# A change to a kernel

A Trainium2 kernel in raw Bass. Each change is traced through the code before it is run; then its result is given, and at the end why.

## The inputs

From the reference program:

~~~python
D_MODEL = 1024
BATCH = 1
SEQ = 512
DEPTH = 2
N_MIXERS = 3
BLOCK = 128
ROPE_THETA = 500000.0
ROPE_FRAC = 4
EPS = 1e-6
NEG_INF = -1e30
A_HEADS = 8
A_QK_DIM = 128
A_ROPE_DIM = A_QK_DIM // ROPE_FRAC
A_NOPE_DIM = A_QK_DIM - A_ROPE_DIM
A_V_DIM = 128
A_KV_RANK = 256
IDX_HEADS = 16
IDX_DIM = 64
TOPK_MAX = 256
B_HEADS = 16
B_KV_HEADS = 4
B_HEAD_DIM = 64
B_WINDOW = 128
C_HEADS = 8
C_HEAD_DIM = 128
C_BRANCHES = ((128, 1), (512, 4), (2048, 16))
MEM_LEN = 256
MEM_HEADS = 4
MEM_HEAD_DIM = 64
MEM_WIDTH = MEM_HEADS * MEM_HEAD_DIM
D_FF = 2816
CONV_WIDTH = 3
MIX_WIDTH = 1024
OUT_IN = MIX_WIDTH + MEM_WIDTH
A_SPLITS = (A_HEADS * A_QK_DIM, A_KV_RANK, A_ROPE_DIM, IDX_HEADS * IDX_DIM, IDX_DIM, IDX_HEADS, MEM_WIDTH)
B_SPLITS = (B_HEADS * B_HEAD_DIM, B_KV_HEADS * B_HEAD_DIM, B_KV_HEADS * B_HEAD_DIM, MEM_WIDTH)
C_SPLITS = (C_HEADS * C_HEAD_DIM, C_HEADS * C_HEAD_DIM, C_HEADS * C_HEAD_DIM, MEM_WIDTH)
N_A = len(range(0, DEPTH, N_MIXERS))
EXPAND = 2
def setup_inputs(seed=0):
    out = dict(first_inputs(seed))
    for name, value in second_inputs(seed + 1).items():
        if name != "x":
            out[name + "_2"] = value
    return out
def setup_inputs(seed=0):
    import zlib
    import numpy as np
    out = dict(_drawn_inputs(seed))
    spreads = {}
    factors = {'g_mem': 8.0,
     'a_kv_norm': 6.797,
     'b_sinks': 5.94,
     'f_conv_b': 2.875,
     'a_norm_2': 5.295,
     'kv_norm_2': 64.0,
     'cmp_pos_k_2': 58.858,
     'cmp_pos_v_2': 30.176,
     'b_norm_2': 64.0,
     'final_norm_2': 29.799,
     'g_ffn': 3.87}
    for name, (base, spread) in spreads.items():
        noise = np.random.default_rng([zlib.crc32(name.encode()), seed]).standard_normal(out[name].shape)
        drawn = base * np.exp(spread * noise) if base else spread * noise
        out[name] = __import__('jax').numpy.asarray(drawn.astype(out[name].dtype))
    for name, factor in factors.items():
        out[name] = (out[name] * factor).astype(out[name].dtype)
    return out
~~~

## The kernel

This version passes the check below. Parts that the changes do not touch are left out, as marked.

~~~python
import concourse.bass as bass
from concourse import mybir
from contextlib import ExitStack
P = 128
S = 512
D = 1024
DT = D // P
NB = S // P
CB = 8
CW = CB * P
MEM = 256
FT = 2816 // P
CT = 2048 // P
DOWN_CHUNKS = -(-FT // CB)
OT = 10
OUT_CHUNKS = DT * OT // CB
EPS = 1e-6
# ... lines 18 to 30 left out
CH, NCHUNKS = {}, 0
for _name, _count in STAGES:
    CH[_name] = NCHUNKS
# ... lines 34 to 38 left out
TL, _t = {}, 0
for _name, _count in TILES:
    TL[_name] = _t
# ... lines 42 to 48 left out
NORMS = [("amix", 8), ("mem", 8), ("ckv", 2), ("affn", 8), ("bmix", 8), ("bffn", 8), ("conv", 8), ("final1", 8),
# ... lines 50 to 53 left out
BEHIND = {"amix": None, "affn": "aout", "bmix": "down0", "bffn": "bout", "final1": "down1", "kv2": "cout",
          "final2": "nout"}
STATS = [name for name, _ in NORMS if name != "q2"]
SUMMED = [name for name in STATS if name != "conv"]
QUEUE = [name for name in SUMMED if name not in BEHIND]
SQBASE = {name: sum(dict(NORMS)[n] for n in SUMMED[:k]) for k, name in enumerate(SUMMED)}
# ... lines 60 to 66 stand in the diff
TN, _t = {}, 0
for _name, _count in TURNS:
# ... lines 69 to 75 left out
        self.name, self.tiles, self.chunks, self.dv, self.scale = name, tiles, chunks, dv, scale
# ... lines 77 to 105 left out
    for name, tiles, units, branches, chunks, dv, dim, out0 in (
            ("aq", 8, [(0, b) for b in range(NB)], ["topk"], 2, 128, 128, 0),
            ("amem", 2, pair, ["mem"], 1, 64, 64, 8), ("bq", 8, pair, ["band"], 1, 64, 64, 0),
            ("bmem", 2, pair, ["mem"], 1, 64, 64, 8), ("nq", 8, pair, ["cmp", "slc", "win"], 1, 64, 64, 0)):
# ... lines 110 to 118 left out
VC, NVEC = {}, 0
for _name, _count in VECS:
    VC[_name] = NVEC
# ... lines 122 to 124 left out
CC, NCONST = {}, 0
# ... lines 126 to 130 left out
class At:
    def __init__(self, base, i=0, per=0):
        assert per % 2 == 0
        self.v = base + i * per if per else base
        self.par = base % 2
        self.half = base // 2 + i * (per // 2) if per else base // 2
        self.args = (base, i, per)
    def __add__(self, k):
        return At(self.args[0] + k, *self.args[1:])
class Links:
    def __init__(self, eng, sem):
        self.eng, self.sem, self.n, self.shift = eng, sem, 0, 0
    def mark(self, instruction):
        self.n += 1
        instruction.then_inc(self.sem, 1)
# ... lines 146 to 150 left out
    def begin(self, i, per):
        self.shift, self.at = i * per, self.n
    def end(self, per, trips):
        assert self.n - self.at == per, (self.n - self.at, per)
        self.n, self.shift = self.at + per * trips, 0
def build(nc, wstream, xin, memin, posin, vecin, cstin, tab2in, out):
    f32, f32r, i32 = mybir.dt.float32, mybir.dt.float32r, mybir.dt.int32
    ALU, ACT = mybir.AluOpType, mybir.ActivationFunctionType
    ds = bass.ds
    place = [-(-nc.sbuf_base // 32) * 32]
    def put(name, cols, dt=f32, at=None):
        if at is None:
            at, place[0] = place[0], place[0] + -(-4 * cols // 32) * 32
            assert place[0] <= nc.sbuf_top, (name, place[0] - nc.sbuf_top)
        return nc.alloc_sbuf_tensor_at(name, [P, cols], dt, offset=at)
    xT = put("xT", DT * S)
# ... lines 167 to 180 stand in the diff
    mem_k1, mem_v1 = put("mem_k1", 4 * MEM, at=mem1), put("mem_v1", 2 * MEM, at=mem1 + 4 * KB)
    sc0 = place[0]
    place[0] += 30 * KB
    s_sb, p_sb, pT = put("s_sb", 2 * S, at=sc0), put("p_sb", 2 * S, at=sc0 + 4 * KB), put("pT", 2 * S, at=sc0 + 8 * KB)
    o_sb, qraw, rtmp = put("o_sb", S, at=sc0 + 12 * KB), put("qraw", S, at=sc0 + 14 * KB), put("rtmp", S, at=sc0 + 16 * KB)
    qs, qn = put("qs", 2 * S, at=sc0 + 18 * KB), put("qn", 2 * S, at=sc0 + 22 * KB)
# ... lines 187 to 198 stand in the diff
    kvf = put("kvf", 2 * S, at=sc0 + 24 * KB)
# ... lines 200 to 207 stand in the diff
    a_k, a_v = put("a_k", 2 * S, at=g0 + 20 * KB), put("a_v", 2 * S, at=g0 + 24 * KB)
    c_hi, c_lo = put("c_hi", 2 * S, f32r, at=g0 + 28 * KB), put("c_lo", 2 * S, f32r, at=g0 + 32 * KB)
# ... lines 210 to 223 left out
    gate = put("gate", NB * 48, at=g1 + 34 * KB)
# ... lines 225 to 228 left out
    fac_f = put("fac_f", S, at=sc0 + 24 * KB)
    fac = {"amix": put("fac_a", S, at=g1 + 42 * KB), "affn": fac_f, "bmix": put("fac_b", S, at=g1 + 40 * KB), "bffn": fac_f,
           "conv": fac_f, "kv2": put("fac_n", S, at=g1 + 16 * KB)}
    tab_a, tab_b = put("tab_a", 2 * S, at=g0 + 16 * KB), put("tab_b", 2 * S, at=g1 + 36 * KB)
    mem_k, mem_v = [mem_k0, mem_k1], [mem_v0, mem_v1]
    ident = cst[:, CC["ident"]:CC["ident"] + P]
# ... lines 235 to 241 stand in the diff
        return C("causal", (NB - 1 - b) * P, (b + 1) * P)
    def ST(k, par):
        return stats[:, 2 * k + par:2 * k + par + 1]
# ... lines 245 to 247 left out
    with ExitStack() as ctx:
# ... lines 249 to 253 left out
        ps = [bank("ps0"), bank("ps1")]
        pt = [bank("pt0"), bank("pt1")]
        po = [bank("po0"), bank("po1")]
        px = po[1]
        ld = {n: sem(f"loaded_{n}") for n in ("mem", "vec", "cst", "pos", "tab2")}
# ... lines 259 to 266 left out
        sq_ready, sq_used = sem("sq_ready"), sem("sq_used")
        var_ready, rs_ready = sem("var_ready"), sem("rs_ready")
        factor_ready = sem("factor_ready")
        fac_ready, tab_ready, fac2_ready = sem("fac_ready"), sem("tab_ready"), sem("fac2_ready")
        conv_ready, x_scaled = sem("conv_ready"), sem("x_scaled")
        kv_scaled, silu_ready, rck_ready, folded = (
            sem("kv_scaled"), sem("silu_ready"), sem("rck_ready"), sem("folded"))
        gsq_ready, gsum_ready, g_used = sem("gsq_ready"), sem("gsum_ready"), sem("g_used")
        r12_ready = sem("r12_ready")
        rest_summed, rest_used = sem("rest_summed"), sem("rest_used")
# ... lines 277 to 288 left out
        act_ready, g_hi_ready, g_ready = sem("act_ready"), sem("g_hi_ready"), sem("g_ready")
# ... lines 290 to 328 left out
        NORM = {
# ... lines 330 to 335 left out
        HIDDEN = [po[0], ps[0]]
        def sum_banks(name):
            return (*ps, *po) if name == "ckv" else (*ps, *pt)
# ... lines 339 to 344 left out
        def sl(start, n):
            return slice(start, start + n) if isinstance(start, int) else ds(start, n)
        def attention_tiles(eng, ph, tile, links=None, per=0):
# ... lines 348 to 434 left out
            def split_lo(c):
                pool.wait_ge(hi_ready, c.v + 1)
                pool.wait_ge(lo_ready, c.v + 2)
                here = slice(c.par * CW, (c.par + 1) * CW)
                nc.gpsimd.tensor_tensor(w_lo[:, here], raw[:, here], w_hi[:, here].bitcast(f32),
                                        ALU.subtract).then_inc(lo_ready, 1)
# ... lines 441 to 503 left out
        def _(act):
            act.sem_inc(sq_used, 2)
            def split_hi(c):
                if isinstance(c.v, int) and c.v >= NCHUNKS:
                    return
                act.wait_ge(chunk_loaded[c.par], c.half * 16 + 16)
                act.wait_ge(chunk_used, c.v + 1)
                nc.scalar.activation(w_hi[:, c.par * CW:(c.par + 1) * CW], raw[:, c.par * CW:(c.par + 1) * CW],
                                     ACT.Copy).then_inc(hi_ready, 1)
# ... lines 513 to 515 left out
            def squares(name, waits):
                src, n, _, _, _, _ = NORM[name]
                for m in range(dict(NORMS)[name]):
                    sem_, value = waits(m)
                    act.wait_ge(sem_, value)
                    act.wait_ge(sq_used, USED[name] + m + 1)
                    nc.scalar.activation(sq[:, (m % 2) * S:(m % 2) * S + n], src[:, m * n:(m + 1) * n],
                                         ACT.Square).then_inc(sq_ready, 1)
            def gained(name, i, j):
                _, _, gain, first, hi, _ = NORM[name]
                m = i * 2 + j
                scale = gg[:, sl(m, 1)] if name == "conv" else vec[:, sl(m + VC[gain] + first, 1)]
                settle(act)
                nc.scalar.activation(hi[:, sl(m * S, S)], xT[:, sl(m * S, S)], ACT.Copy,
# ... lines 530 to 536 stand in the diff
                for m in range(dict(NORMS)[name]):
                    s = HFBASE[name] + m
                    act.wait_ge(hf_ready, s + 1)
                    nc.scalar.activation(hi[:, m * n:(m + 1) * n], hf[:, (s % 4) * S:(s % 4) * S + n],
                                         ACT.Copy).then_inc(hhi_ready, 1)
# ... lines 542 to 548 left out
            def query(ph, i, j):
                c, t = query_at(ph, i, j)
                if ph.name != "amem":
                    act.wait_ge(roped, RP[ph.name] + max(j, 1) if isinstance(i, int) else RP[ph.name] + i * 2 + j)
# ... lines 553 to 636 left out
            def square(name, i, j):
# ... lines 638 to 641 left out
                if not isinstance(m, int) or m >= 2:
                    act.wait_ge(rest_summed, (DT - 1) * list(BEHIND).index(name) + m - 1)
                settle(act)
                nc.scalar.activation(sq[:, j * S:(j + 1) * S], xT[:, sl(m * S, S)], ACT.Square).then_inc(sq_ready, 1)
                if name == "final1":
                    if not isinstance(m, int) or m >= 2:
                        act.wait_ge(gsum_ready, m - 1)
                    settle(act)
                    nc.scalar.activation(gsq[:, j * S:(j + 1) * S], xT[:, sl(m * S, S)], ACT.Square,
                                         scale=vec[:, sl(m + VC["g_final"], 1)]).then_inc(gsq_ready, 1)
            def residual(name, per):
                stage = BEHIND[name]
# ... lines 654 to 663 left out
            def packed_residual(name):
                stage = BEHIND[name]
                for j in range(DT):
                    for c in chunks_of(j):
                        split_hi(At(CH[stage] + c + 2))
# ... lines 669 to 684 stand in the diff
                act.wait_ge(angle_ready, k + 1)
                nc.scalar.activation(tab[:, S:2 * S], ang[:, :], ACT.Sin)
                nc.scalar.activation(tab[:, 0:S], turns[:, :], ACT.Sin).then_inc(sin_ready, 1)
            act.wait_ge(ld["vec"], 16)
# ... lines 689 to 709 left out
            act.wait_ge(v_turned, TN["widx"] + 1)
# ... lines 711 to 757 left out
                        number += 1
            norm_hi("ckv")
# ... lines 760 to 766 stand in the diff
                c, t = At(CH["bfront"] + k), At(TL["bfront"] + k)
                split_hi(c + 2)
                act.wait_ge(roped, RP["bk"] + k + 1)
                take(qraw[:, :], t, c)
            for k in range(2):
                c, t = At(CH["bfront"] + 2 + k), At(TL["bfront"] + 2 + k)
                split_hi(c + 2)
                turn(t, c, TN["bv"] + k, b_v[:, :].rearrange("p (b c) -> p b c", b=NB)[:, :, k * P:(k + 1) * P],
                     bank3(TN["bv"] + k, 0, P), taken=True)
# ... lines 776 to 784 stand in the diff
                split_hi(c + 2)
                take(fa[:, :], t, c)
                split_hi(c + 3)
                split_hi(c + 4)
                act.wait_ge(pj_free[t.par], (t + 2).half + 2)
                nc.scalar.activation(fd[:, :], zr[:, :], ACT.Silu).then_inc(silu_ready, 1)
# ... lines 791 to 793 left out
                nc.scalar.activation(G_hi[:, ds(i * S, S)], fg[:, :], ACT.Copy).then_inc(g_hi_ready, 1)
# ... lines 795 to 798 left out
            def window_hi(k):
                which, part = pieces[k]
                act.wait_ge(win_summed, k + 1)
                nc.scalar.activation(win_hi[which][:, part * CW:(part + 1) * CW], win[:, part * CW:(part + 1) * CW],
                                     ACT.Copy).then_inc(win_hi_ready, 1)
# ... lines 804 to 826 left out
            for s, (kn, vn, branch) in enumerate((("nk_s", "nv_s", "slc"), ("nk_w", "nv_w", "win"))):
# ... lines 828 to 832 left out
                stage = ("nkv_s", "nkv_w")[s]
# ... lines 834 to 851 left out
            with act.Fori(0, 4) as i:
                for k in range(2):
# ... lines 854 to 857 left out
                    nc.scalar.activation(zsil[:, ds((i * 2 + k) * S, S)], kvf[:, t.par * S:(t.par + 1) * S],
                                         ACT.Silu).then_inc(silu_ready, 1)
# ... lines 860 to 862 left out
        def _(dve):
# ... lines 864 to 871 left out
            dve.sem_inc(g_ready, 1)
            dve.wait_ge(setup, 1)
            def split_lo(c):
                if isinstance(c.v, int) and c.v >= NCHUNKS:
                    return
                dve.wait_ge(hi_ready, c.v + 1)
                here = slice(c.par * CW, (c.par + 1) * CW)
                nc.vector.tensor_tensor(w_lo[:, here], raw[:, here], w_hi[:, here].bitcast(f32),
                                        ALU.subtract).then_inc(lo_ready, 1)
            def complete(c):
                dve.wait_ge(chunk_used, c.v + 3)
            def means(name):
                k = dict(NORMS)[name]
                blocks = NORM[name][1] // P
                if name in BEHIND:
                    dve.wait_ge(rest_used, list(BEHIND).index(name) + 1)
                else:
                    dve.wait_ge(sq_used, USED[name] + k + 2)
                if name == "ckv":
                    for b in range(blocks):
                        link.mark(nc.vector.tensor_scalar(vg[:, b:b + 1], sum_banks(name)[b][:, 0:1], 1.0 / (k * P), None,
                                                          ALU.mult))
                    link.catch()
                    link(nc.vector.tensor_tensor(vg[:, 0:NB], vg[:, 0:NB], rsq[:, 0:NB], ALU.mult))
                    nc.vector.tensor_scalar(v4[:, 0:NB], vg[:, 0:NB], EPS, None, ALU.add).then_inc(var_ready, 1)
                    return
                for b in range(blocks):
                    last = nc.vector.tensor_scalar(v4[:, b:b + 1], sum_banks(name)[b][:, 0:1], 1.0 / (k * P), EPS,
                                                   ALU.mult, ALU.add)
                last.then_inc(var_ready, 1)
            def norm(name):
                means(name)
                apply(name)
            def lowest(name, m, j):
                _, _, gain, first, hi, lo = NORM[name]
# ... lines 907 to 914 left out
            def have_factor(name):
                dve.wait_ge(fac_ready, SPREADS.index(name) + 1)
            def scaled(name, dst, t, n=S):
# ... lines 918 to 925 stand in the diff
                dve.wait_ge(rs_ready, n + 1)
                link(nc.vector.tensor_copy(r1[:, 0:NB], r4[:, 0:NB]))
# ... lines 928 to 936 stand in the diff
                def gains(m):
                    return V(gain, first + m)
                q = NQ[name]
                k = NORMS[q][1]
                dve.wait_ge(factor_ready, STATS.index(name) + 1)
# ... lines 942 to 993 left out
            def take_query(ph, i, j):
                c, t = query_at(ph, i, j)
                dve.wait_ge(chunk_used, c.v + 3)
                scaled("kv2", qn[:, j % 2 * S:(j % 2 + 1) * S], t)
# ... lines 998 to 1033 left out
            def scale_pass(ph, i, j, p):
                t, g = i * 2 + j, bank_of(ph, j, p)
                end = unit_of(ph, i, j, (p + 1) * ph.m - 1)
# ... lines 1037 to 1054 left out
                scaled = nc.vector.tensor_tensor(dst[:, :].rearrange("p (r c) -> p r c", r=n),
                                                 po[g][:, :].rearrange("p (r c) -> p r c", r=n),
                                                 c.unsqueeze(2).broadcast_to([P, n, ph.dv]), ALU.mult)
                scaled.then_inc(om_ready if p else o_scaled, 1)
# ... lines 1059 to 1089 left out
            LINKS = {"aq": 2 * (2 + 1), "amem": 0, "bq": 2 * (2 + 2), "bmem": 0, "nq": 2 * (2 + 6)}
            def attention(name, begun=False):
# ... lines 1092 to 1101 stand in the diff
                end = ph.tiles - 1
                scale_pass(ph, 0, end, ph.passes - 1)
                if ph.name == "nq":
                    gate_output(ph, 0, end)
                output_lo(ph, 0, end)
                if name in ("amem", "bmem", "nq"):
                    dve.wait_ge(lo_ready, POOL_CHUNKS[{"amem": "aq", "bmem": "bq", "nq": "nq"}[name]][1] + 2)
            def residual(stage, per):
                name = {"down0": "bmix", "down1": "conv", "cout": "kv2"}.get(stage)
                def two(i, last=False):
                    for j in range(2):
# ... lines 1113 to 1117 left out
                        nc.vector.tensor_tensor(here, here, pj[t.par][:, :], ALU.add).then_inc(pj_free[t.par], 1)
# ... lines 1119 to 1128 left out
            def packed_residual(stage):
                for j in range(DT):
# ... lines 1131 to 1135 left out
                    nc.vector.tensor_tensor(here, here, pj[t.par][:, :], ALU.add).then_inc(pj_free[t.par], 1)
                    dve.wait_ge(pj_free[t.par], t.half + 2)
                    dve.sem_inc(x_ready, 1)
                    lowest({"aout": "affn", "bout": "bffn"}[stage], j, j % 2)
# ... lines 1140 to 1171 stand in the diff
                if k:
                    dve.wait_ge(sin_ready, k)
# ... lines 1174 to 1182 left out
                nc.vector.tensor_scalar(turns[:, :], turns[:, :], -1.0, TWO_PI / 4, ALU.mult,
                                        ALU.add).then_inc(angle_ready, 1)
# ... lines 1185 to 1193 left out
            dve.wait_ge(ld["vec"], 16)
            nc.vector.tensor_scalar(nsink[:, :], vec[:, VC["sinks"]:VC["sinks"] + 16], -1.0, None, ALU.mult)
            nc.vector.tensor_tensor(gg[:, :], vec[:, VC["g_final"]:VC["g_final"] + DT],
                                    vec[:, VC["a_norm"]:VC["a_norm"] + DT], ALU.mult)
# ... lines 1198 to 1203 left out
            dve.wait_ge(ld["cst"], 16)
# ... lines 1205 to 1285 left out
            dve.wait_ge(rs_ready, STATS.index("ckv") + 1)
            nc.vector.tensor_tensor(rck[:, 0:NB], r4[:, 0:NB], rsa[:, 0:NB], ALU.mult).then_inc(rck_ready, 1)
# ... lines 1288 to 1302 left out
            dve.wait_ge(rs_ready, STATS.index("bmix") + 1)
# ... lines 1304 to 1307 left out
            for k in range(4):
# ... lines 1309 to 1313 left out
                else:
# ... lines 1315 to 1317 left out
                    scaled("bmix", vraw[:, :], t)
            attention("bq")
            attention("bmem")
# ... lines 1321 to 1339 stand in the diff
                    link(nc.vector.tensor_scalar(fc[:, :], fb[:, :], w[2], None, ALU.mult))
                    link(nc.vector.scalar_tensor_tensor(out=fc[:, 1:S], in0=fb[:, 0:S - 1], scalar=w[1], in1=fc[:, 1:S],
                                                        op0=ALU.mult, op1=ALU.add))
                    link(nc.vector.scalar_tensor_tensor(out=fc[:, 2:S], in0=fb[:, 0:S - 2], scalar=w[0], in1=fc[:, 2:S],
                                                        op0=ALU.mult, op1=ALU.add))
                    complete(c + 2)
# ... lines 1346 to 1353 stand in the diff
                    link(nc.vector.tensor_tensor(fe[:, :], fe[:, :], fac_f[:, :], ALU.mult))
                    split_lo(c + 5)
                    complete(c + 3)
                    dve.wait_ge(g_ready, m + (2 * FT + 1))
# ... lines 1358 to 1366 stand in the diff
            have_factor("kv2")
            def take_kv(k):
                c, t = At(CH["cmp_kv"] + k), At(TL["cmp_kv"] + k)
# ... lines 1370 to 1373 left out
                nc.vector.tensor_tensor(kvf[:, here], pj[t.par][:, :], fac["kv2"][:, :], ALU.mult).then_inc(kv_scaled, 1)
                dve.wait_ge(kv_scaled, k + 1)
                dve.sem_inc(pj_free[t.par], 1)
            def window(n):
# ... lines 1378 to 1385 left out
                nc.vector.tensor_tensor(win[:, here].rearrange("p (l g n) -> p l g n", l=CB, g=4), tokens, positions,
                                        ALU.add).then_inc(win_summed, 1)
# ... lines 1388 to 1463 left out
            with dve.Fori(0, 4) as i:
                for k in range(2):
# ... lines 1466 to 1468 left out
                    dve.wait_ge(silu_ready, i * 2 + (k + CT - 1))
# ... lines 1470 to 1474 left out
        def _(pe):
# ... lines 1476 to 1481 left out
            def product(acc, w0, cpar, x, first, last):
                col = cpar * CW + w0 * P
                passes = ((w_hi, 0), (w_hi, 1), (w_lo, 0))
                for k, (w, part) in enumerate(passes):
                    mm = nc.tensor.matmul(acc, w[:, col:col + P], x[part], start=first and k == 0, stop=last and k == 2)
# ... lines 1487 to 1491 left out
            def project(c, t, hi, lo, n=S, norm=None, some=range(CB)):
                if 0 in some:
                    arrived(c)
                    free(t)
                for k in some:
                    if norm:
                        pe.wait_ge(*normed(norm, k))
                    mm = product(pj[t.par][:, 0:n], k, c.par, (hi[:, k * n:(k + 1) * n], lo[:, k * n:(k + 1) * n]),
                                 k == 0, k == CB - 1)
                if CB - 1 in some:
                    mm.then_inc(chunk_used, 1)
            def norm(name):
                sums(name)
                spread(name)
            def sums(name):
                n, k = NORM[name][1], dict(NORMS)[name]
                if name in BEHIND:
                    number = list(BEHIND).index(name)
                    pe.wait_ge(rest_summed, (DT - 1) * (number + 1))
                    for b in range(NB):
# ... lines 1512 to 1529 stand in the diff
                if name == "ckv":
                    root = rck
                    pe.wait_ge(rck_ready, 1)
                else:
                    pe.wait_ge(rs_ready, q + 1)
# ... lines 1535 to 1549 stand in the diff
                for b in range(blocks):
                    mm = nc.tensor.transpose(pt[number % 2][0:width, b * P:(b + 1) * P], src[:, b * width:(b + 1) * width],
                                             ident)
                mm.then_inc(v_turned, 1)
# ... lines 1554 to 1556 left out
            def keys_values(i, j):
# ... lines 1558 to 1565 left out
                for b in range(NB):
                    for k in range(2):
                        col = c.par * CW + (2 + k) * P
                        here = slice(k * S + b * P, k * S + (b + 1) * P)
                        for n, (x, w) in enumerate(((c_hi, w_hi), (c_hi, w_lo), (c_lo, w_hi))):
                            mm = nc.tensor.matmul(acc[:, b * P:(b + 1) * P], x[:, here], w[:, col:col + P],
                                                  start=k == 0 and n == 0, stop=k == 1 and n == 2)
                mm.then_inc(chunk_used, 1)
# ... lines 1574 to 1654 left out
            def turn_output(ph, i, j):
                pe.wait_ge(o_scaled, pass_of(ph, i, j, ph.passes - 1) + 1)
                out_bank = po[bank_of(ph, j, ph.passes - 1)]
                for b in range(NB):
                    mm = nc.tensor.transpose(out_bank[:, b * P:(b + 1) * P], o_sb[:, b * P:(b + 1) * P], ident)
# ... lines 1660 to 1691 left out
            def down(stage, per, kt, ready, count):
                pe.wait_ge(ready, count - 2)
                def two(i):
                    for j in range(2):
                        t = At(TL[stage] + j, i, 2)
                        free(t)
                        for n in range(per):
                            c = At(CH[stage] + j * per + n, i, 2 * per)
                            arrived(c)
                            for k in range(n * CB, min(kt, (n + 1) * CB)):
# ... lines 1702 to 1704 left out
                                mm = product(pj[t.par][:, :], k % CB, c.par, (G_hi[:, here], G_lo[:, here]),
                                             k == 0, k == kt - 1)
                            mm.then_inc(chunk_used, 1)
# ... lines 1708 to 1710 left out
            def packed_down(stage):
                for j in range(DT):
                    t = At(TL[stage] + j)
                    free(t)
                    for k in range(OT):
# ... lines 1716 to 1720 left out
                        mm = product(pj[t.par][:, :], w0, c.par, (G_hi[:, here], G_lo[:, here]), k == 0, k == OT - 1)
                        if w0 == CB - 1:
# ... lines 1723 to 1729 stand in the diff
                down(f"down{l}", DOWN_CHUNKS, FT, g_ready, (l + 1) * FT + 1)
            project(At(CH["afront"]), At(TL["afront"]), h_hi, h_lo, norm="amix")
            pe.wait_ge(ld["cst"], 16)
# ... lines 1733 to 1774 left out
            attention("aq")
            attention("amem")
# ... lines 1777 to 1783 stand in the diff
                turn(t, TN["bv"] + k - 2)
            attention("bq")
            attention("bmem")
# ... lines 1787 to 1806 stand in the diff
                t = At(TL["cmp"] + which)
                free(t)
                for n in range(4):
# ... lines 1810 to 1812 left out
                    for step in range(4):
# ... lines 1814 to 1816 left out
                        for k, (x, w) in enumerate(((win_hi, w_hi), (win_hi, w_lo), (win_lo, w_hi))):
                            mm = nc.tensor.matmul(pj[t.par][:, 0:2 * P], x[which][:, here], w[:, cols],
                                                  start=l == 0 and k == 0, stop=l == 15 and k == 2)
                    mm.then_inc(chunk_used, 1)
            def turn_hidden(which):
                pe.wait_ge(hid_f, which + 1)
                for m in range(2):
                    mm = nc.tensor.transpose(HIDDEN[which][:, m * P:(m + 1) * P], hidf[which][:, m * P:(m + 1) * P], ident)
                mm.then_inc(hid_turned, 1)
# ... lines 1826 to 1837 left out
            for which in range(2):
# ... lines 1839 to 1841 left out
                for m in range(2):
                    here = slice((2 * which + m) * P, (2 * which + m + 1) * P)
                    mm = product(pj[t.par][:, 0:P], 2 * which + m, c.par, (hid_hi[:, here], hid_lo[:, here]), m == 0, m == 1)
            mm.then_inc(chunk_used, 1)
# ... lines 1846 to 1855 left out
def kernel(**inputs):
# ... lines 1857 to 1868 left out
    chunks = []
# ... lines 1870 to 1946 left out
    vec = np.concatenate([
        tiles(a["g_mix"].reshape(-1)), tiles(a["g_ffn"].reshape(-1)), tiles(a["g_mem"]), tiles(a["g_final"]),
        tiles(a["a_norm_2"][0]), tiles(a["kv_norm_2"]), tiles(a["b_norm_2"][0]), tiles(a["final_norm_2"]),
        tiles(a["a_kv_norm"][0]), tiles(a["f_conv_w"].reshape(-1)), tiles(a["f_conv_b"].reshape(-1)),
        tiles(a["a_conv_w_2"][0].reshape(-1)), np.broadcast_to(a["b_sinks"][0], (P, 16)),
        positions(a["cmp_pos_k_2"]), positions(a["cmp_pos_v_2"])], 1)
# ... lines 1953 to 1968 left out
    cst = np.concatenate([np.eye(P), np.zeros((P, S - P)), hide_later, hide_far, hide_later, *cmp,
                          (q < 64), (q >= 64), inv128, sgn128, inv64, sgn64, (q >= 31)], 1).astype(f)
# ... lines 1971 to 1986 left out
~~~

## The check

Each version is built for the chip and then run in the instruction-level simulator with its race detector on. The run must end, and the outputs must be finite and agree with the reference within bounds. A version can fail by a data race, a semaphore race, a deadlock, NaN or inf, wrong values, a read of memory that it has not written, or a refusal by the build. The simulator fills memory that was never written with NaN and refuses most reads of bytes that still belong to an earlier tile.

## Change 1, to the kernel above

~~~diff
--- before.py
+++ after.py
@@ -60,7 +60,7 @@
 USED = {name: sum(dict(NORMS)[n] for n in QUEUE[:k]) for k, name in enumerate(QUEUE)}
 SBASE = [sum(k for n, k in NORMS[:q] if n not in PLAIN) for q in range(len(NORMS) + 1)]
 HFBASE = {"mem": 0, "ckv": 8}
-SPREADS = ("amix", "affn", "bmix", "bffn", "conv", "kv2")
+SPREADS = ("amix", "affn", "bmix", "bffn", "kv2")
 RESIDUALS = {name: DT * k for k, name in enumerate(("aout", "down0", "bout", "down1", "cout", "nout"))}
 NBASE = [sum(k for n, k in NORMS[:q] if n != "final1") for q in range(len(NORMS) + 1)]
 TURNS = [("widx", 1), ("memv", 4), ("bv", 2), ("nv_s", 2), ("cmpv", 1), ("nv_w", 2), ("gates", 1)]
@@ -167,14 +167,6 @@
     h_hi, h_lo = put("h_hi", DT * S, f32r), put("h_lo", DT * S, f32r)
     raw = put("raw", 2 * CW)
     w_hi, w_lo = put("w_hi", 2 * CW, f32r), put("w_lo", 2 * CW, f32r)
-    vec, cst, ones = put("vec", NVEC), put("cst", NCONST), put("ones", P)
-    tab64 = put("tab64", 2 * S)
-    v4, r4, mhalf = put("v4", 8), put("r4", 8), put("mhalf", 8)
-    rsm, rsa, rsq, rck = put("rsm", 8), put("rsa", 8), put("rsq", 8), put("rck", 8)
-    stats = put("stats", 8)
-    lsum, esink, coef = put("lsum", 16), put("esink", 16), put("coef", 16)
-    m8 = put("m8", 24)
-    widx = put("widx", NB * 16)
     KB = 1024
     mem1 = place[0]
     place[0] += 6 * KB
@@ -187,12 +179,9 @@
     vraw, ysb = put("vraw", S, at=sc0 + 26 * KB), put("ysb", S, at=sc0 + 28 * KB)
     om = put("om", S, at=sc0 + 26 * KB)
     ktmp = put("ktmp", 2 * S, at=sc0 + 4 * KB)
-    nsink = put("nsink", 16)
-    spare = put("spare", 8)
     fa, fb, fc = put("fa", S, at=sc0), put("fb", S, at=sc0 + 2 * KB), put("fc", S, at=sc0 + 4 * KB)
     ssum = put("ssum", S, at=sc0 + 22 * KB)
     gsq, gsum = put("gsq", 2 * S, at=sc0), put("gsum", S, at=sc0 + 4 * KB)
-    gg, vg, r1, r12 = put("gg", 8), put("vg", 8), put("r1", 8), put("r12", 8)
     fd, fe, fg = put("fd", S, at=sc0 + 6 * KB), put("fe", S, at=sc0 + 8 * KB), put("fg", S, at=sc0 + 10 * KB)
     sq, hf = put("sq", 2 * S, at=sc0 + 12 * KB), put("hf", 4 * S, at=sc0 + 16 * KB)
     fr, zr, fac2 = put("fr", S, at=sc0 + 6 * KB), put("zr", S, at=sc0 + 26 * KB), put("fac2", S, at=sc0 + 28 * KB)
@@ -200,8 +189,18 @@
     g0 = place[0]
     half = FT * S * 4
     place[0] += 2 * half
-    assert place[0] <= nc.sbuf_top, place[0] - nc.sbuf_top
     g1 = g0 + half
+    tab64, ones = put("tab64", 2 * S), put("ones", P)
+    cst, vec = put("cst", NCONST), put("vec", NVEC)
+    v4, r4, mhalf = put("v4", 8), put("r4", 8), put("mhalf", 8)
+    rsm, rsa, rsq, rck = put("rsm", 8), put("rsa", 8), put("rsq", 8), put("rck", 8)
+    stats = put("stats", 8)
+    lsum, esink, coef = put("lsum", 16), put("esink", 16), put("coef", 16)
+    m8 = put("m8", 24)
+    widx = put("widx", NB * 16)
+    nsink = put("nsink", 16)
+    spare = put("spare", 8)
+    gg, vg, r1, r12 = put("gg", 8), put("vg", 8), put("r1", 8), put("r12", 8)
     G_hi, G_lo = put("G_hi", FT * S, f32r, at=g0), put("G_lo", FT * S, f32r, at=g1)
     memn_hi, memn_lo = put("memn_hi", DT * MEM, f32r, at=g0), put("memn_lo", DT * MEM, f32r, at=g0 + 8 * KB)
     memT = put("memT", DT * MEM, at=g1)
@@ -235,7 +234,8 @@
     def V(name, k=0):
         return vec[:, VC[name] + k:VC[name] + k + 1]
     def VD(name, k):
-        return vec[:, ds(k + VC[name], 1)]
+        k = k + VC[name]
+        return vec[:, k:k + 1] if isinstance(k, int) else vec[:, ds(k, 1)]
     def C(name, k=0, n=1):
         return cst[:, CC[name] + k:CC[name] + k + n]
     def causal(b):
@@ -530,7 +530,7 @@
                                      scale=scale).then_inc(hhi_ready, 1)
             def spread_factor(name):
                 act.wait_ge(factor_ready, STATS.index(name) + 1)
-                nc.scalar.activation(fac[name][:, :], (po[0] if name == "conv" else px)[:, :],
+                nc.scalar.activation(fac[name][:, :], px[:, :],
                                      ACT.Copy).then_inc(fac_ready, 1)
             def norm_hi(name):
                 _, n, _, _, hi, _ = NORM[name]
@@ -669,16 +669,21 @@
                     square(name, j // 2, j % 2)
             def feed_forward(l):
                 up, base = CH[f"up{l}"], TL[f"up{l}"]
-                nc.scalar.activation(spare[:, :], mhalf[:, :], ACT.Silu)
-                with act.Fori(0, FT) as i:
-                    split_hi(At(up + 2, i, 2))
-                    act.wait_ge(conv_ready, i + (l * FT + 1))
+                def gate(i, n):
+                    act.wait_ge(conv_ready, i + (l * FT + 1 + n))
                     nc.scalar.activation(fb[:, :], fa[:, :], ACT.Silu).then_inc(act_ready, 1)
-                    split_hi(At(up + 3, i, 2))
-                    t = At(base + 1, i, 2)
+                    split_hi(At(up + 3 + 2 * n, i, 2))
+                    t = At(base + 1 + 2 * n, i, 2)
                     act.wait_ge(pj_free[t.par], t.half + 2)
                     settle(act)
-                    nc.scalar.activation(G_hi[:, ds(i * S, S)], fc[:, :], ACT.Copy).then_inc(g_hi_ready, 1)
+                    nc.scalar.activation(G_hi[:, sl((i + n) * S, S)], fc[:, :], ACT.Copy).then_inc(g_hi_ready, 1)
+                nc.scalar.activation(spare[:, :], mhalf[:, :], ACT.Silu)
+                split_hi(At(up + 2))
+                spread_factor(("affn", "bffn")[l])
+                gate(0, 0)
+                with act.Fori(0, FT - 1) as i:
+                    split_hi(At(up + 4, i, 2))
+                    gate(i, 1)
                 residual(("bmix", "final1")[l], DOWN_CHUNKS)
             def tables(k):
                 tab = (tab64, tab128)[k]
@@ -760,7 +765,6 @@
             attention("aq")
             attention("amem")
             packed_residual("affn")
-            spread_factor("affn")
             feed_forward(0)
             spread_factor("bmix")
             for k in range(2):
@@ -776,9 +780,7 @@
             attention("bq")
             attention("bmem")
             packed_residual("bffn")
-            spread_factor("bffn")
             feed_forward(1)
-            spread_factor("conv")
             nc.scalar.activation(spare[:, :], mhalf[:, :], ACT.Silu)
             with act.Fori(0, CT) as i:
                 c, t = At(CH["conv"], i, 4), At(TL["conv"], i, 4)
@@ -918,8 +920,8 @@
                 nc.vector.tensor_tensor(dst, pj[t.par][:, 0:n], fac[name][:, 0:n], ALU.mult).then_inc(pj_free[t.par], 1)
             def two_norms():
                 n = STATS.index("conv")
+                means("final1")
                 dve.wait_ge(g_used, 1)
-                means("final1")
                 for b in range(NB):
                     link.mark(nc.vector.tensor_scalar(vg[:, b:b + 1], sum_banks("final1")[b][:, 1:2], 1.0 / D, None,
                                                       ALU.mult))
@@ -928,9 +930,13 @@
                 for k in range(2):
                     link(nc.vector.tensor_tensor(vg[:, 0:NB], vg[:, 0:NB], r1[:, 0:NB], ALU.mult))
                 nc.vector.tensor_scalar(v4[:, 0:NB], vg[:, 0:NB], EPS, None, ALU.add).then_inc(var_ready, 1)
+                split_lo(At(CH["conv"] + 2))
                 dve.wait_ge(rs_ready, n + 2)
                 nc.vector.tensor_tensor(r12[:, 0:NB], r1[:, 0:NB], r4[:, 0:NB], ALU.mult).then_inc(r12_ready, 1)
-                dve.wait_ge(factor_ready, n + 2)
+            def two_factors():
+                dve.wait_ge(factor_ready, STATS.index("conv") + 2)
+                link(nc.vector.tensor_copy(fac_f[:, :], po[0][:, :]))
+                link(nc.vector.tensor_tensor(fac2[:, :], fac_f[:, :], po[0][:, :], ALU.mult))
             def apply(name):
                 src, n, gain, first, hi, lo = NORM[name]
                 factor = px
@@ -1092,10 +1098,11 @@
                 ph = ATT[name]
                 if name == "nq":
                     dve.wait_ge(silu_ready, CT + dict(STAGES)["nz"])
-                    for j in range(2):
-                        take_query(ph, 0, j)
+                    take_query(ph, 0, 0)
                 for part in range(0 if begun else 2):
                     query(ph, 0, 0, part)
+                if name == "nq":
+                    take_query(ph, 0, 1)
                 maximum(ph, 0, 0, 0)
                 maximum(ph, 0, 0, 1)
                 attention_tiles(dve, ph, tile, link, LINKS[name])
@@ -1140,32 +1147,38 @@
                     split_lo(At(CH[stage] + chunks_of(j)[-1] + 2))
             def feed_forward(l):
                 up, base = CH[f"up{l}"], TL[f"up{l}"]
-                means(("affn", "bffn")[l])
-                have_factor(("affn", "bffn")[l])
-                with dve.Fori(0, FT) as i:
-                    link.begin(i, 3)
-                    c, t = At(up, i, 2), At(base, i, 2)
+                name = ("affn", "bffn")[l]
+                def gated(i, n):
+                    c, t = At(up + 2 * n, i, 2), At(base + 2 * n, i, 2)
                     complete(c)
-                    w = [VD("f_conv_w", i + (l * 3 + j) * FT) for j in range(3)]
-                    scaled(("affn", "bffn")[l], fr[:, :], t)
+                    w = [VD("f_conv_w", i + ((l * 3 + j) * FT + n)) for j in range(3)]
+                    scaled(name, fr[:, :], t)
                     dve.wait_ge(pj_free[t.par], t.half + 2)
-                    link(nc.vector.tensor_scalar(fa[:, :], fr[:, :], w[2], VD("f_conv_b", i + l * FT), ALU.mult, ALU.add))
+                    link(nc.vector.tensor_scalar(fa[:, :], fr[:, :], w[2], VD("f_conv_b", i + (l * FT + n)), ALU.mult, ALU.add))
                     link(nc.vector.scalar_tensor_tensor(out=fa[:, 1:S], in0=fr[:, 0:S - 1], scalar=w[1], in1=fa[:, 1:S],
                                                         op0=ALU.mult, op1=ALU.add))
                     nc.vector.scalar_tensor_tensor(out=fa[:, 2:S], in0=fr[:, 0:S - 2], scalar=w[0], in1=fa[:, 2:S],
                                                    op0=ALU.mult, op1=ALU.add).then_inc(conv_ready, 1)
-                    split_lo(c + 2)
-                    dve.wait_ge(act_ready, i + (l * FT + 1))
+                    if n:
+                        split_lo(c + 2)
+                    dve.wait_ge(act_ready, i + (l * FT + 1 + n))
                     link(nc.vector.tensor_tensor(fb[:, :], fb[:, :], fac_f[:, :], ALU.mult))
                     complete(c + 1)
-                    dve.wait_ge(g_ready, i + (l * FT + 1))
+                    dve.wait_ge(g_ready, i + (l * FT + 1 + n))
                     nc.vector.tensor_tensor(fc[:, :], fb[:, :], pj[(t + 1).par][:, :],
                                             ALU.mult).then_inc(pj_free[(t + 1).par], 1)
                     split_lo(c + 3)
-                    dve.wait_ge(g_hi_ready, i + (l * FT + 1))
-                    nc.vector.tensor_tensor(G_lo[:, ds(i * S, S)], fc[:, :], G_hi[:, ds(i * S, S)].bitcast(f32),
+                    dve.wait_ge(g_hi_ready, i + (l * FT + 1 + n))
+                    nc.vector.tensor_tensor(G_lo[:, sl((i + n) * S, S)], fc[:, :], G_hi[:, sl((i + n) * S, S)].bitcast(f32),
                                             ALU.subtract).then_inc(g_ready, 1)
-                link.end(3, FT)
+                means(name)
+                split_lo(At(up + 2))
+                have_factor(name)
+                gated(0, 0)
+                with dve.Fori(0, FT - 1) as i:
+                    link.begin(i, 3)
+                    gated(i, 1)
+                link.end(3, FT - 1)
                 residual(f"down{l}", DOWN_CHUNKS)
             def angles(k):
                 width, tab = (("64", tab64), ("128", tab128))[k]
@@ -1321,19 +1334,19 @@
             packed_residual("bout")
             feed_forward(1)
             two_norms()
-            have_factor("conv")
-            link(nc.vector.tensor_tensor(fac2[:, :], fac_f[:, :], po[0][:, :], ALU.mult))
-            with dve.Fori(0, CT // 2) as i:
-                link.begin(i, 12)
+            def convolved(i, o, first=False):
                 for e in range(2):
-                    m = i * 2 + e
-                    c, t = At(CH["conv"] + 4 * e, i, 8), At(TL["conv"] + 4 * e, i, 8)
-                    split_lo(c + 2)
+                    m = i * 2 + (e + 2 * o)
+                    c, t = At(CH["conv"] + 4 * (e + 2 * o), i, 8), At(TL["conv"] + 4 * (e + 2 * o), i, 8)
+                    if not (first and e == 0):
+                        split_lo(c + 2)
                     split_lo(c + 3)
                     dve.wait_ge(pj_free[t.par], t.half + 2)
                     complete(c + 1)
                     nc.vector.tensor_tensor(fb[:, :], fa[:, :], pj[(t + 1).par][:, :],
                                             ALU.mult).then_inc(pj_free[(t + 1).par], 1)
+                    if first and e == 0:
+                        two_factors()
                     dve.wait_ge(pj_free[(t + 1).par], (t + 1).half + 2)
                     link(nc.vector.tensor_tensor(fb[:, :], fb[:, :], fac2[:, :], ALU.mult))
                     w = [VD("a_conv_w", m + j * CT) for j in range(3)]
@@ -1346,8 +1359,8 @@
                     nc.vector.tensor_tensor(zr[:, :], pj[t.par][:, :], fac_f[:, :], ALU.mult).then_inc(pj_free[t.par], 1)
                     split_lo(c + 4)
                     if e == 0:
-                        here = xT[:, ds(i * S, S)]
-                        nc.vector.scalar_tensor_tensor(out=here, in0=here, scalar=VD("g_final", i), in1=px[:, :],
+                        here = xT[:, sl((i + o) * S, S)]
+                        nc.vector.scalar_tensor_tensor(out=here, in0=here, scalar=VD("g_final", i + o), in1=px[:, :],
                                                        op0=ALU.mult, op1=ALU.mult).then_inc(x_scaled, 1)
                     dve.wait_ge(silu_ready, m + 1)
                     link(nc.vector.tensor_tensor(fe[:, :], fc[:, :], fd[:, :], ALU.mult))
@@ -1358,9 +1371,13 @@
                     nc.vector.tensor_tensor(fg[:, :], fe[:, :], pj[(t + 3).par][:, :],
                                             ALU.mult).then_inc(pj_free[(t + 3).par], 1)
                     dve.wait_ge(g_hi_ready, m + (2 * FT + 1))
-                    nc.vector.tensor_tensor(G_lo[:, ds(m * S, S)], fg[:, :], G_hi[:, ds(m * S, S)].bitcast(f32),
+                    nc.vector.tensor_tensor(G_lo[:, sl(m * S, S)], fg[:, :], G_hi[:, sl(m * S, S)].bitcast(f32),
                                             ALU.subtract).then_inc(g_ready, 1)
-            link.end(12, CT // 2)
+            convolved(0, 0, True)
+            with dve.Fori(0, CT // 2 - 1) as i:
+                link.begin(i, 12)
+                convolved(i, 1)
+            link.end(12, CT // 2 - 1)
             dve.wait_ge(x_scaled, DT)
             residual("cout", 2)
             means("kv2")
@@ -1512,18 +1529,18 @@
                         mm = nc.tensor.matmul(sum_banks(name)[b][:, 0:1], ssum[:, b * P:(b + 1) * P], ones[:, 0:1],
                                               start=True, stop=True)
                     mm.then_inc(rest_used, 1)
-                if name == "final1":
-                    pe.wait_ge(gsum_ready, DT - 1)
-                    for b in range(NB):
-                        mm = nc.tensor.matmul(sum_banks(name)[b][:, 1:2], gsum[:, b * P:(b + 1) * P], ones[:, 0:1],
-                                              start=True, stop=True)
-                    mm.then_inc(g_used, 1)
                 for m in range(0 if name in BEHIND else k):
                     pe.wait_ge(sq_ready, SQBASE[name] + m + 1)
                     for b in range(n // P):
                         mm = nc.tensor.matmul(sum_banks(name)[b][:, 0:1], sq[:, (m % 2) * S + b * P:(m % 2) * S + (b + 1) * P],
                                               ones[:, 0:1], start=m == 0, stop=m == k - 1)
                     mm.then_inc(sq_used, 1)
+            def gained_sums():
+                pe.wait_ge(gsum_ready, DT - 1)
+                for b in range(NB):
+                    mm = nc.tensor.matmul(sum_banks("final1")[b][:, 1:2], gsum[:, b * P:(b + 1) * P], ones[:, 0:1],
+                                          start=True, stop=True)
+                mm.then_inc(g_used, 1)
             def spread(name):
                 n, q = NORM[name][1], STATS.index(name)
                 root = r4
@@ -1535,15 +1552,15 @@
                 for b in range(n // P):
                     mm = nc.tensor.transpose(px[:, b * P:(b + 1) * P], root[:, b:b + 1].broadcast_to([P, P]), ident)
                 mm.then_inc(factor_ready, 1)
-            def first_two(chunks, tiles, name, spread_):
+            def first_two(stage, name):
                 for some in (range(0, 7), range(7, CB)):
-                    project(At(CH[chunks]), At(TL[tiles]), h_hi, h_lo, norm="conv" if name == "final1" else name, some=some)
+                    project(At(CH[stage]), At(TL[stage]), h_hi, h_lo, norm=name, some=some)
                     if 0 in some:
                         sums(name)
                 for some in (range(0, 5), range(5, CB)):
-                    project(At(CH[chunks] + 1), At(TL[tiles] + 1), h_hi, h_lo, some=some)
+                    project(At(CH[stage] + 1), At(TL[stage] + 1), h_hi, h_lo, some=some)
                     if 0 in some:
-                        spread_(name)
+                        spread(name)
             def turn(t, number, src=None, width=P, blocks=NB):
                 pe.wait_ge(pj_free[t.par], t.half + 2)
                 src = vraw[:, :] if src is None else src
@@ -1723,7 +1740,7 @@
                             mm.then_inc(chunk_used, 1)
             def feed_forward(l):
                 up, base = CH[f"up{l}"], TL[f"up{l}"]
-                first_two(f"up{l}", f"up{l}", ("affn", "bffn")[l], spread)
+                first_two(f"up{l}", ("affn", "bffn")[l])
                 with pe.Fori(1, FT) as i:
                     for k in range(2):
                         project(At(up + k, i, 2), At(base + k, i, 2), h_hi, h_lo)
@@ -1777,7 +1794,7 @@
             pe.wait_ge(out_ready, ATT["amem"].first_tile + 2 + 1)
             packed_down("aout")
             feed_forward(0)
-            first_two("bfront", "bfront", "bmix", spread)
+            first_two("bfront", "bmix")
             for k in range(2, 4):
                 c, t = At(CH["bfront"] + k), At(TL["bfront"] + k)
                 project(c, t, h_hi, h_lo)
@@ -1787,20 +1804,28 @@
             pe.wait_ge(out_ready, ATT["bmem"].first_tile + 2 + 1)
             packed_down("bout")
             feed_forward(1)
-            def spread_two(name):
+            def spread_two():
                 pe.wait_ge(r12_ready, 1)
                 for bank_, roots in ((po[0], r12), (po[1], r1)):
                     for b in range(NB):
                         mm = nc.tensor.transpose(bank_[:, b * P:(b + 1) * P], roots[:, b:b + 1].broadcast_to([P, P]), ident)
                     mm.then_inc(factor_ready, 1)
-            first_two("conv", "conv", "final1", spread_two)
+            for some in (range(0, 7), range(7, CB)):
+                project(At(CH["conv"]), At(TL["conv"]), h_hi, h_lo, norm="conv", some=some)
+                if 0 in some:
+                    sums("final1")
+            for some in (range(0, 2), range(2, CB)):
+                project(At(CH["conv"] + 1), At(TL["conv"] + 1), h_hi, h_lo, some=some)
+                if 0 in some:
+                    gained_sums()
+            spread_two()
             for k in range(2, 4):
                 project(At(CH["conv"] + k), At(TL["conv"] + k), h_hi, h_lo)
             with pe.Fori(1, CT) as i:
                 for k in range(4):
                     project(At(CH["conv"] + k, i, 4), At(TL["conv"] + k, i, 4), h_hi, h_lo)
             down("cout", 2, CT, g_ready, 2 * FT + CT + 1)
-            first_two("cmp_kv", "cmp_kv", "kv2", spread)
+            first_two("cmp_kv", "kv2")
             for k in range(2, 4):
                 project(At(CH["cmp_kv"] + k), At(TL["cmp_kv"] + k), h_hi, h_lo)
             for which in range(2):
~~~

### Trace

1. Hunks in order.
- `SPREADS` loses "conv".
- The small tensors (`vec`, `cst`, `ones`, `tab64`, `stats` and others) move behind the G region.
- `VD` accepts an int.
- `spread_factor` always reads `px`.
- ACT `feed_forward` peels trip 0 and takes in `spread_factor`; both outer calls and the conv spread go.
- `two_norms` swaps `means("final1")` with the `g_used` wait and adds a `split_lo`. `two_factors` is new.
- "nq" moves `take_query(ph, 0, 1)` after the queries.
- DVE `feed_forward` peels trip 0.
- The DVE conv loop becomes `convolved`, also peeled.
- PE moves the gsum matmuls into `gained_sums`, drops the `spread_` argument, and runs `spread_two` after chunk conv+1.

2. Layout. The same `put` calls run with the same sizes, each rounded to 32 bytes, and `put` asserts `place[0] <= nc.sbuf_top`. G occupies two halves of 22*512*4 = 45056 bytes = 44 KB. Views at `g1 + 42 * KB` of 2 KB end exactly at 44 KB, so they do not reach the tensors that now follow. The sum of sizes is unchanged.

3. Factor counts. `fac_ready` now rises for amix, affn, bmix, bffn and kv2, and `have_factor("kv2")` waits for index 4 + 1 = 5. The conv increment and `have_factor("conv")` both go. `factor_ready` still gets two increments from `spread_two`, and `two_factors` waits `STATS.index("conv") + 2`, which needs both. These agree.

4. ACT `feed_forward`, first trips. Order: `split_hi(up+2)`, spread, `gate(0, 0)` with `split_hi(up+3)`; then trip i=0 gives up+4 and up+5, i=10 gives up+24 and up+25, i=20 gives up+44 and up+45. The old loop covered up+2 to up+45 as well. `conv_ready` waits are l*22+1, then up to l*22+22. On DVE, `split_lo(up+2)` precedes `gated(0, 0)`, which splits only up+3; `n` = 1 splits c+2 and c+3, from up+4 to up+45. Links: three inside `gated`, and `link.end(3, FT - 1)` counts 21 trips with the first trip outside. Right.

5. Could the new order block? `split_hi(up+2)` waits for chunk up to be used. PE finishes it after `sums(name)`, which needs only `rest_summed`. PE's `spread` needs `rs_ready`, which starts from `means`, and DVE issues `means` before `split_lo(up+2)`. Then `factor_ready` rises, ACT copies `px`, and `have_factor` passes. No cycle appears in the printed lines.

6. Conv start, as a cycle check. DVE: `means("final1")` waits `rest_used`; then `g_used`; then the second variance; then `split_lo(conv+2)`, whose `hi_ready` comes from ACT's first `split_hi(c + 2)` after chunk conv. PE: conv, `sums`, two products of conv+1, `gained_sums`, the rest, `spread_two` behind `r12_ready`. DVE reaches `r12_ready` without anything from conv+2. Tile conv+1 is freed by DVE's `fb` product, issued before `two_factors`. conv+2 reuses the bank that ACT's `take(fa...)` frees. This ends without a deadlock.

7. `convolved` indices. First call: m = 0, 1. Loop i=0: m = 2, 3; i=3: m = 8, 9; i=6: m = 14, 15. `xT` gains go to tiles 0, then i+1 up to 7. That is eight `x_scaled` increments for `DT`. The two links of `two_factors` fall outside the loop, so the per-trip 12 is undisturbed. `fac_f` and `fac2` are written before their first uses at the `fb` and `zr` products. `px` holds the r1 spread by then, since `factor_ready` counts both transposes groups.

8. `fa` lies at sc0, over `gsq`'s first half, and ACT no longer waits for the conv factor before `take(fa[:, :], t, c)`. Is Pool's last read of that half (tile 6) earlier? ACT waits through `split_hi(c + 2)` for chunk conv, whose PE stream waited `rest_summed` complete. The Pool order of the gsum add for tile 6 against the last rest add is in lines left out, so this stays open. `fb` and `fc` are safe: `complete(c + 1)` covers conv+1, which contains `gained_sums` and its wait for `gsum_ready`.

9. PSUM banks of the two sums. `sum_banks("final1")` is `(*ps, *pt)`. `sums("final1")` writes `sum_banks(name)[b][:, 0:1]` for four blocks and increments `rest_used`. DVE's `means` waits only `rest_used`, then reads `sum_banks(name)[b][:, 0:1]` in all four banks. `gained_sums` writes `sum_banks("final1")[b][:, 1:2]` in those same four banks, over all 128 partitions. Does anything hold PE until DVE has read?

10. PE's path between the two: product 7 of conv, `arrived` and `free` for conv+1, two products, then `pe.wait_ge(gsum_ready, DT - 1)`. The splits and frees for conv+1 belong to the preceding residual work, before `means`. `gsum_ready` is a count fed by the `gsq` squares, whose inputs precede the means. No `var_ready`, `rs_ready` or `r12_ready` wait stands before `gained_sums`; the first is in `spread_two`, after it. In the old order PE issued both sums and DVE waited `g_used` before `means`, which excluded overlap. The new order removes exactly that edge.

11. Do disjoint columns help? The Trainium skill's PSUM page says two engines in one bank and quadrant collide whether or not the bytes coincide, and that guarding must be by bank. Column 0 against column 1 of one bank is therefore unsafe. The values themselves would survive: `start=True` clears written bits, not data. Nine matmuls lie between the end of `sums` and the new writes, and DVE needs four short instructions, so on a typical timing they do not meet. That is distance, not an order.

12. "nq": `take_query(ph, 0, 1)` now follows both query parts. It waits on `chunk_used` and writes the other half of `qn`. What `query` waits for is left out; tile 0's rope needs only the first half. `VD` with ints yields the same column.

13. Weighing. Counts, layout and deadlock checks hold. The unordered access is DVE's `means("final1")` read against PE's `gained_sums` write in `ps` and `pt`, met at the start of the conv stage. A detector working on order would report it as a bank conflict; one that compares simulated times or bytes could let it through. The open `fa`/`gsq` order points at the same class. The forecast is a data race, with a fair chance of a pass.

Verdict before the run: it fails with a data race (chance of passing: 40 in 100).

### Result

The version failed with a data race.

~~~text
PsumBankConflict: PSUM bank conflict (core 0): DVE READ(ps0) and the earlier PE WRITE(ps0) both use PSUM bank 2, partitions 0-31, and nothing orders them: the earlier instruction is PE instruction #5829 and engine DVE is only synchronized with PE instructions through #5819.
Prior Instruction I-11813 :  PE Matmult wait:S[gsum_ready]>=7 out=[dt.float32@ps0_set+1:[[512, 128], [1, 1]]] in=[dt.float32@ones_85_set:[[128, 128], [1, 1]], dt.float32@gsum_74_set:[[512, 128], [1, 128]]] start_tensor_calc=True stop_tensor_calc=True tile_size=(128, 128) tile_position=(0, 0) 
Current Instruction I-5928 : DVE TensorScalarPtr wait:S[rest_used]>=5 out=[dt.float32@v4_88_set:[[8, 128], [1, 1]]] in=[dt.float32@ps0_set:[[512, 128], [1, 1]], 0.0009765625, 0.000001] op0=AluOpType.mult reverse0=False op1=AluOpType.add reverse1=False apply_transpose=False is_tensor_scalar_addr=False is_scalar_tensor_tensor=False is_tensor_tensor_scan=False negate_second_output=False 
~~~

## Trying a fix

Steps 9 to 11 found it: PE #5829, the `gsum_ready` >= 7 matmul of `gained_sums`, writes column 1 of `ps0`, while DVE's `means("final1")`, waiting only `rest_used` >= 5, reads column 0 and knows PE through #5819. PE needs a wait that follows that read; it keeps `means` early.

~~~diff
--- before.py
+++ after.py
@@ -1537,4 +1537,5 @@
                     mm.then_inc(sq_used, 1)
             def gained_sums():
+                pe.wait_ge(rs_ready, STATS.index("conv") + 1)
                 pe.wait_ge(gsum_ready, DT - 1)
                 for b in range(NB):
~~~

The root counted by `rs_ready` n + 1 follows the `var_ready` increment of the last `means` read, so all four banks are free before column 1 is written. DVE reaches `means` after `sums` alone, so no cycle is visible; the root's producer is left out and likely waits only for `var_ready`. The later root is ordered after the first, so the count is safe. The open `fa` and `gsq` order could still show a hidden race. Chance of passing: 80 in 100.

The patched version passed the check.

The run confirms that the wait closes the reported conflict and that no cycle arises; the patched version was not run on a chip. The patch cures the fault. It orders slightly more than the read needs, since PE also waits for the root, and gives up the overlap of `gained_sums` with it. `means` stays early. That this root follows `var_ready` was a guess at left-out lines, marked likely.

## Why change 1 failed

The deciding rule is on the Trainium skill's PSUM page: guard by bank and quadrant, not by address, so distinct columns of `ps0` do not help. Before the change DVE's wait for `g_used` above `means("final1")` kept all of PE's sums ahead of the read.

By that page a TensorE write meeting a VectorE read there raises `PSUM_COLLISION` and mostly gives wrong data. The missing order is a real chip hazard; whether the accesses would overlap in time was not run.

The trace in hindsight. Steps 9 to 11 decided it.

Step 11's count of nine matmuls is right: a `product` is three matmuls (`passes` has three entries), and one product of conv plus two of conv+1 stand there. Its sentence that the values would survive is true only of the clearing by `start=True`; by the page that step names, a read that collides mostly returns wrong data, disjoint columns included. Step 6 has one false sentence, that DVE reaches `r12_ready` without anything from conv+2: `split_lo(At(CH["conv"] + 2))` stands before the `r12` product and waits `hi_ready` for that chunk. The chunk must therefore be loaded and split by ACT first, which needs chunk conv used but not `r12_ready`, so the absence of a deadlock still holds.

Step 10 guessed that the splits and frees for conv+1 precede `means`; those lines are partly left out. Step 8's `fa`/`gsq` doubt rested on left-out Pool lines. The repair does not touch that order and the patched version passed, so the simulator did not object to it; the chip is not settled by that. Step 12's query waits also rested on left-out lines.

To carry over. When a wait moves below a PSUM read, list every matmul that the wait used to cover, and check that each one that writes the bank and quadrant being read, even in another column, is still ordered against the read.
